# A change to a kernel

A Trainium2 kernel in raw Bass. Each change is traced through the code before it is run; then its result is given, and at the end why.

## The inputs

From the reference program:

~~~python
D_MODEL = 2048
BATCH = 1
SEQ = 256
DEPTH = 2
N_MIXERS = 4
EPS = 1e-6
SSM_D_INNER = 2 * D_MODEL
SSM_HEAD_DIM = 64
SSM_N_HEADS = SSM_D_INNER // SSM_HEAD_DIM
SSM_N_GROUPS = 8
SSM_HEADS_PER_GROUP = SSM_N_HEADS // SSM_N_GROUPS
SSM_D_STATE = 128
SSM_CONV = 4
SSM_CHUNK = 128
SSM_CONV_DIM = SSM_D_INNER + 2 * SSM_N_GROUPS * SSM_D_STATE
SSM_IN_DIM = SSM_D_INNER + SSM_CONV_DIM + SSM_N_HEADS
NSA_N_HEADS = 16
NSA_HEAD_DIM = D_MODEL // NSA_N_HEADS
NSA_KV_GROUPS = 4
NSA_HEADS_PER_GROUP = NSA_N_HEADS // NSA_KV_GROUPS
NSA_KV_DIM = NSA_KV_GROUPS * NSA_HEAD_DIM
NSA_CMP_STRIDE = 16
NSA_CMP_BLOCK = 2 * NSA_CMP_STRIDE
NSA_CMP_HIDDEN = 256
NSA_SEL_BLOCK = 64
NSA_TOP_N = 16
NSA_WINDOW = 512
NSA_Q_BLOCK = 32
NSA_IN_DIM = NSA_N_HEADS * NSA_HEAD_DIM + 6 * NSA_KV_DIM + 3 * NSA_N_HEADS
NSA_FORCE = 1e4
GDN_QK_HEADS = 16
GDN_V_HEADS = 32
GDN_HEAD_DIM = 128
GDN_KEY_DIM = GDN_QK_HEADS * GDN_HEAD_DIM
GDN_VAL_DIM = GDN_V_HEADS * GDN_HEAD_DIM
GDN_CONV = 4
~~~

The reference program's inputs, by name, type and shape:

~~~text
x: float32 [1, 256, 2048]
mix_norm: float32 [2, 2048]
ffn_norm: float32 [2, 2048]
ssm_w_in: float32 [1, 2048, 10304]
ssm_conv_w: float32 [1, 4, 6144]
ssm_conv_b: float32 [1, 6144]
ssm_dt_bias: float32 [1, 64]
ssm_a_log: float32 [1, 64]
ssm_d: float32 [1, 64]
ssm_norm: float32 [1, 4096]
ssm_w_out: float32 [1, 4096, 2048]
nsa_w_in: float32 [1, 2048, 5168]
nsa_q_norm: float32 [1, 128]
nsa_k_norm: float32 [1, 128]
nsa_cmp_pos: float32 [1, 32, 128]
nsa_cmp_k_w1: float32 [1, 4096, 256]
nsa_cmp_k_w2: float32 [1, 256, 128]
nsa_cmp_v_w1: float32 [1, 4096, 256]
nsa_cmp_v_w2: float32 [1, 256, 128]
nsa_w_out: float32 [1, 2048, 2048]
gdn_w_in: float32 [0, 2048, 12352]
gdn_conv_w: float32 [0, 4, 8192]
gdn_a_log: float32 [0, 32]
gdn_dt_bias: float32 [0, 32]
gdn_norm: float32 [0, 128]
gdn_w_out: float32 [0, 4096, 2048]
sgu_w_in: float32 [0, 2048, 8192]
sgu_norm: float32 [0, 4096]
sgu_w_s: float32 [0, 16, 128, 128]
sgu_b_s: float32 [0, 16, 128]
sgu_w_out: float32 [0, 4096, 2048]
ffn_w_gu: float32 [2, 2048, 11264]
ffn_conv_w: float32 [2, 3, 5632]
ffn_conv_b: float32 [2, 5632]
ffn_w_down: float32 [2, 5632, 2048]
~~~

## The kernel

This version passes the check below. Parts that the changes do not touch are left out, as marked.

~~~python
from contextlib import ExitStack
import numpy as np
import concourse.bass as bass
from concourse import mybir
P = 128
T = 256
L = 128
D_TILES = 2048 // P
RING = 4
UNIT = 8
WARM = 16
EPS = 1e-6
# ... lines 13 to 16 left out
HEADS = GROUPS * GH
S_TILES = XT_G * GROUPS
FFN_TILES = 5632 // P
KVG = 4
HPG = 4
NCMP = T // 16 - 1
CMP_L = 32
CMP_N = 2 * KVG * NCMP
KVS_ORDER = [0, 1, 2, 3, 8, 9, 10, 11, 4, 5, 6, 7, 12, 13, 14, 15]
CMP_GAPS = [3, 4, 5, 5, 6, 7, 8, 8, 9, 10, 11, 11, 12, 13, 14, 14]
# ... lines 27 to 32 stand in the diff
ALU = mybir.AluOpType
AX = mybir.AxisListType
UNITS_OF = {16: [8, 8], 32: [8, 8, 8, 8], 44: [8, 7, 7, 8, 7, 7]}
CONST = {}
# ... lines 37 to 44 left out
class Phase:
    def __init__(self, before, blocks, tiles, dram, first_tile=0, per_body=2, banks=None, together=1, first_banks=None):
        self.unit0 = before.unit0 + before.units if before else 0
        self.tile0 = before.tile0 + before.tiles if before else 0
        self.blocks, self.tiles, self.dram, self.first = blocks, tiles, dram, first_tile
# ... lines 50 to 62 left out
    def plan(self, i):
        return self.first_order if isinstance(i, int) and i == 0 else self.order
    def ends(self, i):
        return {v: k for v, (k, c) in enumerate(self.plan(i)) if c == len(self.cuts) - 1}
class Woven(Phase):
    def __init__(self, before, blocks, tiles, dram, tile_order, gaps, inner):
        super().__init__(before, blocks, tiles, dram, 0, tiles)
        self.tile_order, self.inner = tile_order, inner
        self.order, at = [], 0
        for k in range(tiles):
            self.order += [(k, 0), (k, 1)]
            for _ in range(gaps.count(k)):
                self.order.append((None, at))
                at += 1
# ... lines 77 to 82 left out
    def source(self, v):
        k, c = self.order[v]
        n = UNIT * P
        if k is None:
            part = slice(c % 8 * n // 2, (c % 8 + 1) * n // 2)
            return self.inner[c // 8 * 2:c // 8 * 2 + 2, :, part].rearrange("m p n -> p m n")
        return self.dram[self.tile_order[k], :, c * n:(c + 1) * n]
def trunk(nc, x_in, consts_in, head_in, w_ssm_in, w_ssm_out, w_gu0, w_gu1, w_down0, w_down1, w_nsa_in,
# ... lines 91 to 106 left out
    ctx = ExitStack()
    with ctx:
        def sb(name, shape, dt=F32, on=None):
            return (on or ctx).enter_context(nc.sbuf_tensor(name, shape, dt))
        def sem(name):
            return ctx.enter_context(nc.semaphore(name))
# ... lines 113 to 119 left out
        ident = sb("ident", [P, P])
# ... lines 121 to 154 left out
        with ExitStack() as st:
            with ExitStack() as st2:
                cin = [sb(f"cin{i}", [P, CMP_L * CMP_N], F32R, st2) for i in range(2)]
            o_nsa = sb("o_nsa", [P, D_TILES, 2 * T], F32R, st)
            kv = sb("kv", [P, 24, T], F32, st)
            q = sb("q", [P, D_TILES, T], F32, st)
            chid = sb("chid", [P, 4, KVG * NCMP], F32, st)
            w2 = sb("w2", [P, 4, P], F32, st)
            kvt = sb("kvt", [P, KVG, 4, P], F32, st)
# ... lines 164 to 175 stand in the diff
            nm = sb("nm", [P, HPG, 6], F32, st)
            den = sb("den", [P, HPG, 6], F32, st)
            cf = sb("cf", [P, HPG, 6], F32, st)
            cin_f = [q[:, 8 * i:8 * i + 8].rearrange("p a t -> p (a t)")[:, 0:CMP_L * KVG * NCMP].rearrange(
                "p (l g n) -> p l g n", l=CMP_L, g=KVG) for i in range(2)]
            ksq = [q[:, 2 * n:2 * n + 2].rearrange("p a t -> p (a t)") for n in range(4)]
            kcsq = q[:, 8, 0:KVG * NCMP]
            halves = [q[0:CMP_N, 9 + i] for i in range(2)]
            fold = sb("fold", [P, KVG * NCMP], F32, st)
            krs = sb("krs", [P, 4 * KVG], F32, st)
            kdiag = q[:, 0:8].rearrange("p a t -> p (a t)").rearrange("p (n k) -> p n k", k=L)
            keys = [kc[:, 0:2, NCMP:], kc[:, 2:4, NCMP:], kv[:, 16:18], kv[:, 18:20]]
            krc = sb("krc", [P, KVG * NCMP], F32, st)
            q_st, qsq = q[:, 0:HPG], q[:, HPG:2 * HPG]
            prs = [pr2[:, 0], pr2[:, 1], q[:, 13:16].rearrange("p a t -> p (a t)").rearrange("p (b n) -> p b n", b=2)]
            pts = [kv[:, 8:12].rearrange("p (b a) t -> p b (a t)", b=2), q[:, 9:13].rearrange("p (b a) t -> p b (a t)", b=2)]
            v_st = kv[:, 6:8].rearrange("p a t -> p (a t)")
        ps = [ctx.enter_context(nc.psum_tensor(f"ps{i}", [P, 2 * T], F32)) for i in range(8)]
        def bank(p, i, k):
            if p.first_banks and isinstance(i, int) and i == 0:
                return ps[p.first_banks[k]]
            return ps[p.banks[k % len(p.banks)]]
        cum_dram = nc.dram_tensor("cum_scratch", (HEADS, T), F32, kind="Internal").ap()
        raw_landed = [sem(f"raw_landed{i}") for i in range(RING)]
# ... lines 200 to 229 left out
        h_formed, hid_rounded, hid_ready = sem("h_formed"), sem("hid_rounded"), sem("hid_ready")
        w2_landed, cin_formed, cin_rounded, cin_ready = sem("w2_landed"), sem("cin_formed"), sem("cin_rounded"), sem("cin_ready")
# ... lines 232 to 237 stand in the diff
        gexp_ready, gsig_step, gt_done, gt_ready = sem("gexp_ready"), sem("gsig_step"), sem("gt_done"), sem("gt_ready")
        qsq_ready, qss_done, qstd_ready, rq_step = sem("qsq_ready"), sem("qss_done"), sem("qstd_ready"), sem("rq_step")
        floor_set, mask_zero, mask_ready = sem("floor_set"), sem("mask_zero"), sem("mask_ready")
        cmp_masked, cmp_max = sem("cmp_masked"), sem("cmp_max")
        staged, scores_done, masked, nm_ready, exp_done = sem("staged"), sem("scores_done"), sem("masked"), sem("nm_ready"), sem("exp_done")
        den_step, cf_ready, probs_ready, turned_p, pt0_ready = sem("den_step"), sem("cf_ready"), sem("probs_ready"), sem("turned_p"), sem("pt0_ready")
        o_done, pt1_ready, o_rounded, o_ready = sem("o_done"), sem("pt1_ready"), sem("o_rounded"), sem("o_ready")
# ... lines 245 to 261 left out
        def norm_weight(n, m):
            at = CONST["ffn_norm" if n % 2 else "mix_norm"] + n // 2 * D_TILES
            return cst[:, bass.ds(m + at, 1)]
        EARLY_UNITS, LATE_UNITS = [0, 1, 4, 7], [4, 5, 6, 7]
        def is_body(i, n):
            return isinstance(i, int) and i == n
        OPENING = [(0, 0), (1, 0), (0, 1), (1, 1)]
        def q_bodies(eng, body, attend):
            body(0)
            body(1)
            with eng.Fori(2, KVG) as g:
                body(g)
            for v in range(8):
                attend(KVG - 1, v)
        block = ctx.enter_context(nc.Block())
        @block.sync
        def _(sp):
            def load(p):
                def body(i):
                    for v in range(p.body):
                        w = p.unit0 + v + i * p.body
                        slot = (p.unit0 + v) % RING
                        if not isinstance(w, int) or w >= RING:
# ... lines 285 to 290 left out
                        if is_body(w, 1) or is_body(w, 2):
# ... lines 292 to 307 left out
        def _(act):
# ... lines 309 to 311 left out
            def round_unit(c, n, i=0, step=0):
# ... lines 313 to 318 left out
                act.activation(w_hi[:, slot, 0:n * P], raw[:, slot, 0:n * P], ACT.Copy).then_inc(unit_rounded, 1)
            def take_cross(p, i, k, n=T):
# ... lines 321 to 325 left out
                act.activation(cross[:, (p.tile0 + k) % 2, 0:n], bank(p, i, k)[:, n:2 * n], ACT.Copy).then_inc(cross_copied, 1)
# ... lines 327 to 339 left out
            for k in range(4):
                act.wait_ge(xy_ready, k + 1)
                act.activation(xn[:, 4 * k:4 * k + 4, 0:T], xy[k][:], ACT.Copy).then_inc(xn_rounded, 1)
# ... lines 343 to 354 left out
            def conv_first(p, g, k, c):
# ... lines 356 to 358 left out
                act.activation(cv[:], xpad[:, 3:3 + T], ACT.Identity, scale=cst[:, bass.ds(n * 4 + (CONST["ssm_conv_w"] + 3), 1)],
                               bias=cst[:, bass.ds(n + CONST["ssm_conv_b"], 1)]).then_inc(conv_begun, 1)
# ... lines 361 to 372 left out
            def scan_sbt(g):
                act.wait_ge(turned, g + 1)
                act.activation(sbt[:], ps[4][:, 0:3 * L], ACT.Copy).then_inc(sbt_ready, 1)
# ... lines 376 to 385 left out
            def scan_state(g):
                act.wait_ge(state_done, g + 1)
                act.activation(xw[:], ps[4][:], ACT.Copy).then_inc(state_ready, 1)
# ... lines 389 to 394 left out
            def scan_round(g):
                act.wait_ge(yn_ready, g + 1)
                act.activation(y_ssm[:, bass.ds(g * XT_G, XT_G), 0:T], yz[:], ACT.Copy).then_inc(y_rounded, 1)
            def ssm_body(g, nxt, scan=True):
                p = ph["ssm"]
                for v in range(p.body):
# ... lines 401 to 416 left out
                    elif v == 10:
                        act.wait_ge(cum_ready, 2)
                        act.activation(wcum[0:HEADS, 6], wcum[0:HEADS, 5], ACT.Copy, scale=-1.0).then_inc(ncum_ready, 1)
                        act.activation(wcum[0:HEADS, 7, 0], wcum[0:HEADS, 5, 0], ACT.Exp, scale=-1.0,
                                       bias=wcum[0:HEADS, 5, 0, L - 1:L]).then_inc(wend_ready, 1)
                    elif v == 14:
                        act.wait_ge(tk_formed, 1)
                        act.activation(tk[:], ps[3][:, 0:5 * HEADS].rearrange("p (a h) -> p a h", a=5), ACT.Copy).then_inc(tk_ready, 1)
# ... lines 425 to 438 left out
            def weighted(n, m, p):
                act.wait_ge(tile_out, p.tile0 + 1 + m)
                act.activation(xn[:, bass.ds(m, 1), 0:T], resid[:, bass.ds(m, 1)], ACT.Copy, scale=norm_weight(n, m)).then_inc(xn_rounded, 1)
# ... lines 442 to 457 left out
            def ffn(l, p_gu, p_down):
                def body(j, nxt):
                    jj = j + l * FFN_TILES
                    gate_at = 2 if is_body(j, 0) else 1
                    for v in range(4):
# ... lines 463 to 467 left out
                        if v == gate_at + 1:
                            act.wait_ge(tile_out, p_gu.tile0 + 1 + 2 * j)
                            act.wait_ge(gate_act, jj)
                            act.activation(gcv[:], gpad[:, 2:2 + T], ACT.Identity,
                                           scale=cst[:, bass.ds(j * 3 + (CONST["ffn_conv_w"] + 3 * l * FFN_TILES + 2), 1)],
                                           bias=cst[:, bass.ds(j + (CONST["ffn_conv_b"] + l * FFN_TILES), 1)]).then_inc(gconv_begun, 1)
# ... lines 474 to 477 left out
                        if v == 3:
                            take_cross(p_gu, j, 1)
                            act.wait_ge(h_formed, jj + 1)
                            act.activation(hid[:, bass.ds(j, 1), 0:T], up[:].rearrange("p (o t) -> p o t", o=1), ACT.Copy).then_inc(hid_rounded, 1)
# ... lines 482 to 485 left out
            def plain_tiles(p, body_extra=None):
                def body(i, nxt):
                    for v in range(p.body):
                        round_unit(p.unit0 + RING + v, nxt[v], i, p.body)
                        if v == 2 and p is ph["kvc"] and is_body(i, 0):
# ... lines 491 to 499 left out
            def cin_round(i):
                act.wait_ge(cin_formed, i + 1)
                act.activation(cin[i][:, 0:CMP_L * CMP_N].rearrange("p (l n) -> p l n", l=CMP_L)[:, :, 0:KVG * NCMP],
                               cin_f[i].rearrange("p l g n -> p l (g n)"), ACT.Copy).then_inc(cin_rounded, 1)
# ... lines 504 to 507 left out
            def key_std():
                act.wait_ge(kss_done, 1)
                act.activation(krs[:], ps[6][:, 0:4 * KVG], ACT.Sqrt, scale=1.0 / P, bias=eps[:, 0:1]).then_inc(kstd_ready, 1)
            def cmp_copy(i):
                act.wait_ge(unit_used, p.unit0 + p.inner_at[8 * i + 7] + 1)
                act.wait_ge(cin_ready, 2)
                act.activation(halves[i], ps[7][0:CMP_N, 0:T], ACT.Copy).then_inc(cmp_copied, 1)
# ... lines 515 to 518 left out
            def values_turned(g):
                act.wait_ge(vt_done, g + 1)
                act.activation(kvt[:, g].rearrange("p a d -> p (a d)"), ps[2 + g][:], ACT.Copy).then_inc(vt_ready, 1)
# ... lines 522 to 535 left out
            def exps(G, h):
                u = h % 3
                act.wait_ge(nm_ready, G * HPG + (h + 1))
                for b in range(3):
                    for c in range(2):
                        rows = prc[:, u, c, 0:NCMP] if b == 0 else prs[u][:, b - 1, 0:L] if c == 0 else prs[u][:, b - 1, L:3 * L]
                        last = act.activation(rows, rows, ACT.Exp, scale=rq[:, c, h:h + 1],
                                              bias=nm[:, h, 2 * b + c:2 * b + c + 1], accum_out=den[:, h, 2 * b + c:2 * b + c + 1])
                last.then_inc(exp_done, 1)
# ... lines 545 to 551 stand in the diff
                               ACT.Copy).then_inc(o_rounded, 1)
            def attend(G, v):
                if v == 0:
                    act.wait_ge(qss_done, G + 1)
                    act.wait_ge(exp_done, HPG * G)
                    act.activation(rq[:], ps[6][:, 0:2 * HPG].rearrange("p (c h) -> p c h", c=2), ACT.Sqrt,
                                   bias=eps[:, 1:2]).then_inc(qstd_ready, 1)
                if 3 <= v <= 6:
                    pt0_copy(G, v - 3)
                if 1 <= v <= 4:
                    exps(G, v - 1)
                if v >= 5:
                    o_round(G, v - 5)
                if v == 7:
                    o_round(G, 3)
            def q_body(g):
                p = ph["q"]
                for v in range(p.body):
                    round_unit(p.unit0 + RING + v, UNIT, g, p.body)
                    if v % 2:
                        take_cross(p, g, v // 2)
                    if not is_body(g, 0):
                        attend(g - 1, v)
                    elif v == 0:
# ... lines 576 to 580 left out
                    elif v == 2:
                        values_turned(3)
                        act.wait_ge(kcmp_done, 1)
                        act.activation(kcsq, ps[6][:, 0:KVG * NCMP], ACT.Square).then_inc(ksq_ready, 1)
                    elif v == 4:
                        act.wait_ge(kss_done, 2)
                        act.activation(krc[:], ps[6][:, P:P + KVG * NCMP], ACT.Sqrt, scale=1.0 / P,
                                       bias=eps[:, 0:1]).then_inc(kstd_ready, 1)
            def last_attend(G, v):
                attend(G, v)
                if v in LATE_UNITS:
                    round_unit(ph["nsa_out"].unit0 + RING + LATE_UNITS.index(v), UNIT)
            q_bodies(act, q_body, last_attend)
            out_tiles(ph["nsa_out"], 3)
            ffn(1, ph["gu1"], ph["down1"])
        @block.tensor
        def _(pe):
            def gemm_unit(p, i, v, x, n=T):
                k, cut = p.plan(i)[v]
                k0, slot = sum(p.cuts[:cut]), (p.unit0 + v) % RING
# ... lines 601 to 603 left out
                if p.first_banks and is_body(i, 1):
                    pe.wait_ge(tile_out, p.tile0)
                elif cut == 0 and not (p.first_banks and is_body(i, 0)) and (not isinstance(i, int) or t + i * p.per_body >= before):
# ... lines 607 to 609 left out
            def blocks(acc, x, kbs, slot, n_blocks, n=T, quarters=False):
                for b, kb in enumerate(kbs):
                    cols = slice(b * P, (b + 1) * P)
# ... lines 613 to 615 left out
                    mm = pe.matmul(acc[:, 0:2 * n], w_hi[:, slot, cols], x[:, kb, 0:2 * n], start=False, stop=(kb == n_blocks - 1),
                                   skip_group_check=True)
                mm.then_inc(unit_used, 1)
            def cmp_unit(p, v, u):
# ... lines 620 to 625 left out
                for b in range(4):
                    l = u % 8 * 4 + b
                    rows = cin[i][:, l * CMP_N:(l + 1) * CMP_N]
                    hi, lo = (w[:, slot].rearrange("p (m n) -> p m n", m=2)[:, :, b * P:(b + 1) * P] for w in (w_hi, w_lo))
                    pe.matmul(acc, rows, hi, start=(l == 0), stop=False)
                    mm = pe.matmul(acc, rows, lo, start=False, stop=(l == CMP_L - 1))
                mm.then_inc(unit_used, 1)
            def cmp_fold(i):
# ... lines 634 to 637 left out
                for f in range(2):
                    mm = pe.matmul(ps[FOLD_BANK[i]][:, f * KVG * NCMP:(f + 1) * KVG * NCMP], halves[i][:, f * P:(f + 1) * P],
                                   fold[0:CMP_N], start=True, stop=True)
                mm.then_inc(cmp_folded, 1)
# ... lines 642 to 662 left out
            for c in range(4):
                pe.wait_ge(xsq_ready, c + 1)
                for m in range(4):
                    mm = pe.matmul(ps[2][:, 0:T], ones[:], xsq[c][:, m], start=(c + m == 0), stop=(c + m == 6))
            mm.then_inc(ssum_done, 1)
# ... lines 668 to 674 left out
            def turn_dt():
                pe.wait_ge(ncum_ready, 1)
                pe.wait_ge(wend_ready, 1)
                for a, src in enumerate((wcum[0:HEADS, 4, 0], wcum[0:HEADS, 4, 1], wcum[0:HEADS, 6, 0], wcum[0:HEADS, 6, 1],
                                         wcum[0:HEADS, 7, 0])):
                    mm = pe.transpose(ps[3][:, a * HEADS:(a + 1) * HEADS], src, ident[0:HEADS, 0:HEADS])
                mm.then_inc(tk_formed, 1)
            def scan_turn(g):
# ... lines 683 to 687 left out
                for c in range(2):
                    cut = slice(c * L, (c + 1) * L)
# ... lines 690 to 692 left out
                pe.transpose(ps[4][:, 2 * L:3 * L], bc[:, 0, 0:L], ident[:]).then_inc(turned, 1)
# ... lines 694 to 697 left out
            def scan_y(g):
# ... lines 699 to 701 left out
                for h in range(GH):
# ... lines 703 to 706 left out
                    mm = pe.matmul(y[:, L:T], xw[:, xh], cex[:, h], start=False, stop=True)
                mm.then_inc(y_done, 1)
# ... lines 709 to 754 left out
            def key_sums():
                pe.wait_ge(ksq_ready, 4)
                for a in range(4 * KVG):
                    mm = pe.matmul(ps[6][:, a:a + 1], ksq[a // 4][:, (a % 4) * L:(a % 4 + 1) * L], ones[:, 0:1], start=True, stop=True)
                mm.then_inc(kss_done, 1)
# ... lines 760 to 764 left out
            def turn_values(g):
                pe.wait_ge(tile_out, ph["kvs"].tile0 + 12 + g + 1)
                pe.wait_ge(k_ready, g + 1)
                for a in range(4):
                    tile = (12, 20)[a // 2] + g
                    mm = pe.transpose(ps[2 + g][:, a * P:(a + 1) * P], kv[:, tile, (a % 2) * L:(a % 2 + 1) * L], ident[:])
                mm.then_inc(vt_done, 1)
# ... lines 772 to 782 left out
            def compressed():
                pe.wait_ge(w2_landed, 16)
                pe.wait_ge(chid_ready, 2)
                for m in range(2):
                    mm = pe.matmul(ps[6][:, 0:KVG * NCMP], w2[:, m], chid[:, m], start=(m == 0), stop=(m == 1))
                mm.then_inc(kcmp_done, 1)
                for g in range(KVG):
                    for m in range(2):
                        mm = pe.matmul(ps[7][0:NCMP, g * P:(g + 1) * P], chid[:, 2 + m, g * NCMP:(g + 1) * NCMP], w2[:, 2 + m],
                                       start=(m == 0), stop=(m == 1))
                mm.then_inc(vcmp_done, 1)
            def turn_gates():
                pe.wait_ge(gexp_ready, 1)
                pe.wait_ge(vcmp_out, 1)
                for c in range(2):
                    mm = pe.transpose(ps[7][:, c * 48:(c + 1) * 48], gate[0:48, c * L:(c + 1) * L], ident[0:48, 0:48])
                mm.then_inc(gt_done, 1)
            kvf, kcf = kv[:].rearrange("p a t -> p (a t)"), kc[:].rearrange("p g n -> p (g n)")
            def query_sums(G):
                pe.wait_ge(qsq_ready, HPG * (G + 1))
                pe.wait_ge(pt0_ready, HPG * G)
                for h in range(HPG):
                    for c in range(2):
                        a = c * HPG + h
                        mm = pe.matmul(ps[6][:, a:a + 1], qsq[:, h, c * L:(c + 1) * L], ones[:, 0:1], start=True, stop=True)
                mm.then_inc(qss_done, 1)
            def scores(G, h):
                pe.wait_ge(masked, G * HPG + h)
                pe.wait_ge(tile_out, ph["q"].tile0 + (h + 1) + G * HPG)
                n = NCMP + L
                pe.matmul(ps[2][:, 0:n], q_st[:, h, 0:L], kcf[:, bass.ds(G * (NCMP + T), n)], start=True, stop=True)
                pe.matmul(ps[2][:, n:n + NCMP + T], q_st[:, h, L:T], kcf[:, bass.ds(G * (NCMP + T), NCMP + T)], start=True, stop=True)
                pe.matmul(ps[3][:, 0:L], q_st[:, h, 0:L], kvf[:, bass.ds((G + 16) * T, L)], start=True, stop=True)
                mm = pe.matmul(ps[3][:, L:3 * L], q_st[:, h, L:T], kvf[:, bass.ds((G + 16) * T, T)], start=True, stop=True)
                mm.then_inc(scores_done, 1)
            def turn_probs(G, h):
                u = h % 3
                pe.wait_ge(probs_ready, G * HPG + (h + 1))
                pe.wait_ge(pt0_ready, G * HPG + h)
# ... lines 822 to 829 stand in the diff
                pe.wait_ge(staged, G + 1)
                pe.wait_ge(pt0_ready, G * HPG + (h + 1))
                pe.wait_ge(pt1_ready, G * HPG + (h + 1))
                if not isinstance(G, int) or G * HPG + h >= 2:
                    pe.wait_ge(o_ready, G * HPG + (h - 1))
# ... lines 835 to 842 stand in the diff
                if v < 4:
                    scores(G, v)
                if v == 0:
# ... lines 846 to 848 left out
            def q_body(g):
                if is_body(g, 1):
                    pe.wait_ge(k_ready, 5)
                for v in range(ph["q"].body):
                    gemm_unit(ph["q"], g, v, xn)
                    if not is_body(g, 0):
# ... lines 855 to 861 left out
                    elif v == 3:
                        pe.wait_ge(ksq_ready, 5)
                        pe.matmul(ps[6][:, P:P + KVG * NCMP], ones[:], kcsq, start=True, stop=True).then_inc(kss_done, 1)
                    elif v == 5:
                        turn_gates()
            def last_attend(G, v):
                attend(G, v)
                if v == 0:
                    pe.wait_ge(o_ready, UNIT)
                if v == EARLY_UNITS[2]:
                    pe.wait_ge(masked, D_TILES)
                if v in EARLY_UNITS:
                    gemm_unit(ph["nsa_out"], 0, EARLY_UNITS.index(v), o_nsa)
            q_bodies(pe, q_body, last_attend)
            pe.wait_ge(o_ready, D_TILES)
            for v in range(RING, ph["nsa_out"].body):
                gemm_unit(ph["nsa_out"], 0, v, o_nsa)
            spacer(4, kv[:, 16])
            gemm(ph["nsa_out"], o_nsa, first=1)
            ffn(1, ph["gu1"], ph["down1"])
        @block.vector
        def _(dve):
            TT, TS, STT = dve.tensor_tensor, dve.tensor_scalar, dve.scalar_tensor_tensor
            def split_unit(c, n, i=0, step=0):
# ... lines 886 to 889 left out
                TT(w_lo[:, slot, 0:n * P], raw[:, slot, 0:n * P], w_hi[:, slot, 0:n * P].bitcast(F32), ALU.subtract).then_inc(unit_split, 1)
            def tile_sum(p, i, k, dst, n=T):
                dve.wait_ge(cross_copied, p.tile0 + k + 1 + i * p.per_body)
                summed = TT(dst, bank(p, i, k)[:, 0:n], cross[:, (p.tile0 + k) % 2, 0:n], ALU.add)
                if p.tile0 in SCALED:
                    summed.then_inc(raw_sum, 1)
                    dve.wait_ge(raw_sum, SCALED[p.tile0] + k + 1 + i * p.per_body)
                    TT(dst, dst, rstd[:] if len(dst.shape) == 2 else rstd[:].unsqueeze(1), ALU.mult).then_inc(tile_out, 1)
# ... lines 898 to 906 left out
            def scaled(k):
                TT(xy[k][:], xg[k][:], rstd[:].unsqueeze(1).broadcast_to([P, 4, T]), ALU.mult).then_inc(xy_ready, 1)
            def rest(k):
                dve.wait_ge(xn_rounded, k + 1)
                TT(xn[:, 4 * k:4 * k + 4, T:2 * T], xy[k][:], xn[:, 4 * k:4 * k + 4, 0:T].bitcast(F32), ALU.subtract).then_inc(xn_ready, 1)
# ... lines 912 to 967 left out
            def conv_tap_of(g, k, j):
# ... lines 969 to 973 left out
                STT(cv[:], xpad[:, j:j + T], cst[:, bass.ds(n * 4 + (CONST["ssm_conv_w"] + j), 1)], cv[:], ALU.mult, ALU.add).then_inc(conv_tap, 1)
            def per_head(a, g):
                return tk[:, a, bass.ds(g * GH, GH)].unsqueeze(2).broadcast_to([P, GH, HD])
            def scan_xdt(g):
# ... lines 978 to 984 left out
                TT(xw[:].rearrange("p (h d) -> p h d", h=GH), xdt[:, 0].rearrange("p (h d) -> p h d", h=GH), per_head(4, g), ALU.mult).then_inc(xw_ready, 1)
# ... lines 986 to 991 left out
            def scan_yz(g):
# ... lines 993 to 1000 left out
                TT(yz[:], yz[:], sz[:], ALU.mult).then_inc(yz_step, 1)
# ... lines 1002 to 1008 left out
            def scan_rest(g):
                dve.wait_ge(y_rounded, g + 1)
                TT(y_ssm[:, bass.ds(g * XT_G, XT_G), T:2 * T], yz[:], y_ssm[:, bass.ds(g * XT_G, XT_G), 0:T].bitcast(F32), ALU.subtract).then_inc(y_ready, 1)
# ... lines 1012 to 1044 left out
            def weighted_rest(n, m):
                flat = lambda a: a.rearrange("p o t -> p (o t)")
                dve.wait_ge(xn_rounded, XN_READY[n] - D_TILES + 1 + m)
                STT(flat(xn[:, bass.ds(m, 1), T:2 * T]), flat(resid[:, bass.ds(m, 1)]), norm_weight(n, m),
                    flat(xn[:, bass.ds(m, 1), 0:T]).bitcast(F32), ALU.mult, ALU.subtract).then_inc(xn_ready, 1)
            def out_tiles(p, n):
                def body(i, nxt):
                    for v in range(p.body):
# ... lines 1053 to 1060 left out
                        if v in p.ends(i):
# ... lines 1062 to 1064 left out
                            row = resid[:, bass.ds(m, 1)].rearrange("p o t -> p (o t)")
                            dve.wait_ge(cross_copied, p.tile0 + k + 1 + i * p.per_body)
                            TT(row, row, cross[:, t], ALU.add).then_inc(resid_step, 1)
                            dve.wait_ge(resid_step, RESID[p.tile0] + k + 1 + i * p.per_body)
                            TT(row, bank(p, i, k)[:, 0:T], row, ALU.add).then_inc(tile_out, 1)
# ... lines 1070 to 1073 left out
            def ffn(l, p_gu, p_down):
                dve.memset(gpad[:, 0:2], 0.0).then_inc(gpad_set, 1)
                dve.wait_ge(gpad_set, l + 1)
                def body(j, nxt):
                    jj = j + l * FFN_TILES
                    gate_at = 2 if is_body(j, 0) else 1
                    for v in range(4):
# ... lines 1081 to 1093 left out
                        if v == 3:
# ... lines 1095 to 1098 left out
                            TT(up[:], up[:], gact[:], ALU.mult).then_inc(h_formed, 1)
                            dve.wait_ge(hid_rounded, jj + 1)
                            row = hid[:, bass.ds(j, 1)].rearrange("p o t -> p (o t)")
                            TT(row[:, T:2 * T], up[:], row[:, 0:T].bitcast(F32), ALU.subtract).then_inc(hid_ready, 1)
# ... lines 1103 to 1106 left out
            def plain_tiles(p, dst):
                def body(i, nxt):
                    for v in range(p.body):
                        split_unit(p.unit0 + RING + v, nxt[v], i, p.body)
                        if v == 2 and p is ph["kvc"] and is_body(i, 0):
# ... lines 1112 to 1115 left out
            plain_tiles(ph["kvc"], lambda m: kv[:, bass.ds(m, 1)].rearrange("p o t -> p (o t)"))
            plain_tiles(ph["gates"], lambda m: gate[:])
            TT(kqn[:], col("k_norm"), col("q_norm"), ALU.mult).then_inc(kqn_ready, 1)
            def cin_form(i, g):
                dve.wait_ge(tile_out, ph["kvc"].tile0 + 8)
                for half in range(2):
                    a = CONST["pos"] + 16 * half
                    last = TT(cin_f[i][:, 16 * half:16 * half + 16, g],
                              kv[:, 4 * i + g].rearrange("p (n l) -> p l n", l=16)[:, :, half:half + NCMP],
                              cst[:, a:a + 16].unsqueeze(2).broadcast_to([P, 16, NCMP]), ALU.add)
                if g == KVG - 1:
                    last.then_inc(cin_formed, 1)
            def cin_rest(i):
                n = KVG * NCMP
                both = cin[i][:, 0:CMP_L * CMP_N].rearrange("p (l n) -> p l n", l=CMP_L)
                dve.wait_ge(cin_rounded, i + 1)
                TT(both[:, :, n:2 * n], cin_f[i].rearrange("p l g n -> p l (g n)"), both[:, :, 0:n].bitcast(F32), ALU.subtract).then_inc(cin_ready, 1)
# ... lines 1133 to 1140 left out
            def key_diagonals(half):
                a = slice(2 * KVG * half, 2 * KVG * (half + 1))
                TT(kdiag[:, a], ident[:].unsqueeze(1).broadcast_to([P, 2 * KVG, L]), krs[:, a].unsqueeze(2).broadcast_to([P, 2 * KVG, L]),
                   ALU.mult).then_inc(kdiag_ready, 1)
            p = ph["kvs"]
            for v in range(p.body):
                split_unit(p.unit0 + RING + v, UNIT)
                if v in p.ends(0):
                    k = p.ends(0)[v]
                    tile_sum(p, 0, k, kc[:, KVS_ORDER[k], NCMP:] if KVS_ORDER[k] < KVG else kv[:, 8 + KVS_ORDER[k]])
# ... lines 1151 to 1162 left out
            def mask(G, h):
                u = h % 3
                dve.wait_ge(scores_done, G * HPG + (h + 1))
                dve.wait_ge(turned_p, G * HPG + h // 3)
                TT(prc[:, u, :, 0:NCMP], ps[2][:, 0:2 * (NCMP + L)].rearrange("p (c n) -> p c n", c=2)[:, :, 0:NCMP], mskc[:], ALU.add).then_inc(cmp_masked, 1)
                for b in range(2):
                    for c, cut in enumerate((slice(0, L), slice(L, 3 * L))):
                        at = cut.start + (0 if b else (c + 1) * NCMP)
                        last = dve.tensor_tensor_reduce(prs[u][:, b, cut], ps[2 + b][:, at:at + (c + 1) * L], msk[:, cut], 1.0, NEG,
# ... lines 1172 to 1178 stand in the diff
                    dve.wait_ge(qstd_ready, G + 1)
                    dve.reciprocal(rq[:], rq[:]).then_inc(rq_step, 1)
                dve.wait_ge(rq_step, G + 1)
                STT(nm[:, h].rearrange("p (b c) -> p b c", b=3), mx[:, h].rearrange("p (b c) -> p b c", b=3), -1.0,
                    rq[:, :, h:h + 1].rearrange("p c o -> p o c").broadcast_to([P, 3, 2]), ALU.mult, ALU.mult).then_inc(nm_ready, 1)
            def normalise(G, h):
                u = h % 3
                H = G * HPG + h
# ... lines 1187 to 1191 left out
                TT(cf[:, h].rearrange("p (b c) -> p b c", b=3), den[:, h].rearrange("p (b c) -> p b c", b=3),
                   gate_t[:].rearrange("p c (b h) -> p b c h", b=3)[:, :, :, bass.ds(H, 1)].rearrange("p b c o -> p b (c o)"),
# ... lines 1194 to 1196 left out
                TT(prc[:, u, :, 0:NCMP], prc[:, u, :, 0:NCMP], cf[:, h, 0:2].unsqueeze(2).broadcast_to([P, 2, NCMP]), ALU.mult)
                for c, cut in enumerate((slice(0, L), slice(L, 3 * L))):
                    rows = prs[u][:, :, cut]
                    last = TT(rows, rows, by_c[:, 1:3, c:c + 1].broadcast_to([P, 2, (c + 1) * L]), ALU.mult)
# ... lines 1201 to 1208 stand in the diff
                TT(row[:, T:2 * T], ps[4 + h % 2][:, 0:T], row[:, 0:T].bitcast(F32), ALU.subtract).then_inc(o_ready, 1)
            def attend(G, v):
                if 3 <= v <= 6:
                    pt1_copy(G, v - 3)
                if v < 4:
                    mask(G, v)
                if 1 <= v <= 4:
                    normalise(G, v - 1)
                if v >= 5:
                    o_rest(G, v - 5)
                if v == 7:
                    o_rest(G, 3)
            def q_body(g):
                p = ph["q"]
                for v in range(p.body):
                    split_unit(p.unit0 + RING + v, UNIT, g, p.body)
                    if v % 2:
                        if is_body(g, 0):
                            dve.wait_ge(kbc_done, 4)
                        else:
                            dve.wait_ge(scores_done, (g - 1) * HPG + (v // 2 + 1))
                        tile_sum(p, g, v // 2, q_st[:, v // 2])
                    if not is_body(g, 0):
# ... lines 1232 to 1238 stand in the diff
                        dve.wait_ge(krs_ready, 2)
                        by_group = [a.rearrange("p (g n) -> p g n", g=KVG) for a in (ps[6][:, 0:KVG * NCMP], krc[:])]
                        STT(kc[:, :, 0:NCMP], by_group[0], kqn[:], by_group[1], ALU.mult, ALU.mult).then_inc(k_ready, 1)
                    elif v == 6:
# ... lines 1243 to 1245 left out
                        dve.reciprocal(gate_t[:], gate_t[:]).then_inc(gt_ready, 1)
                        dve.wait_ge(mask_ready, 1)
                        dve.wait_ge(gt_ready, 1)
                        dve.memset(prc[:], FLOOR).then_inc(floor_set, 1)
                        dve.wait_ge(floor_set, 1)
            def last_attend(G, v):
                attend(G, v)
                if v in LATE_UNITS:
                    split_unit(ph["nsa_out"].unit0 + RING + LATE_UNITS.index(v), UNIT)
            q_bodies(dve, q_body, last_attend)
            out_tiles(ph["nsa_out"], 3)
            ffn(1, ph["gu1"], ph["down1"])
        @block.gpsimd
        def _(pool):
            pool.memset(ones[:], 1.0).then_inc(ones_set, 1)
            pool.memset(ident[:], 0.0).then_inc(ident_zero, 1)
            pool.wait_ge(ident_zero, 1)
            pool.affine_select(out=ident[:], in_=ident[:], compare_op=ALU.not_equal, fill=1.0, base=0, pattern=[[-1, P]],
                               channel_multiplier=1).then_inc(ident_set, 1)
            def stream_squares(n, p):
                def ready(m):
                    pool.wait_ge(tile_out, p.tile0 + 1 + m)
                def add(m):
                    ready(m)
                    row = resid[:, bass.ds(m, 1)].rearrange("p o t -> p (o t)")
                    pool.wait_ge(ssq_step, D_TILES * (n - 1) + m)
                    pool.tensor_tensor(psq[:], row, row, ALU.mult).then_inc(sq_formed, 1)
# ... lines 1273 to 1287 left out
            def scan(g):
                pool.wait_ge(y_done, g)
                pool.dma_start(wcum[:].rearrange("p h c l -> p h (c l)"), cum_dram[bass.ds(g * GH, GH), :].partition_broadcast(P)).then_inc(cum_landed, 16)
                pool.dma_start(cex[:], cum_dram[bass.ds(g * GH, GH), L:T].partition_broadcast(P)).then_inc(cum_landed, 16)
                if not is_body(g, 0):
# ... lines 1293 to 1296 left out
                pool.tensor_tensor(yz[:], xf[:], cst[:, bass.ds(g * XT_G + CONST["ssm_d"], XT_G)].unsqueeze(2).broadcast_to([P, XT_G, T]),
# ... lines 1298 to 1319 left out
            pool.affine_select(out=fold[:], in_=fold[:], compare_op=ALU.not_equal, fill=1.0, base=0, pattern=[[-1, KVG * NCMP]],
                               channel_multiplier=1).then_inc(fold_half, 1)
            pool.wait_ge(fold_half, 1)
            pool.affine_select(out=fold[:], in_=fold[:], compare_op=ALU.not_equal, fill=1.0, base=-KVG * NCMP, pattern=[[-1, KVG * NCMP]],
                               channel_multiplier=1).then_inc(fold_set, 1)
            pool.wait_ge(kbc_done, 4)
            def stage(G):
                pool.wait_ge(o_done, G * HPG)
                pool.tensor_copy(v_st, kvt[:, bass.ds(G, 1)].rearrange("p o a d -> p (o a d)"))
                pool.tensor_copy(vcs[:], vcn[:, bass.ds(G, 1)].rearrange("p o d -> p (o d)")).then_inc(staged, 1)
            def query_squares(g):
                for h in range(HPG):
# ... lines 1332 to 1339 stand in the diff
            with pool.Fori(2, KVG) as g:
                stage(g - 1)
                query_squares(g)
            stage(KVG - 1)
# ... lines 1344 to 1352 left out
def kernel(**inputs):
# ... lines 1354 to 1361 left out
    for g in range(GROUPS):
        xs = slice(x_at + g * XT_G * P, x_at + (g + 1) * XT_G * P)
# ... lines 1364 to 1403 left out
~~~

## The check

Each version is built for the chip and then run in the instruction-level simulator with its race detector on. The run must end, and the outputs must be finite and agree with the reference within bounds. A version can fail by a data race, a semaphore race, a deadlock, NaN or inf, wrong values, a read of memory that it has not written, or a refusal by the build. The simulator fills memory that was never written with NaN and refuses most reads of bytes that still belong to an earlier tile. The race detector takes semaphore waits and drains, with what follows from them, as order. Queue order serves between TensorE's matmuls and transposes, except in the row-tile case below; on another engine it does not order a compute instruction's write after an earlier compute instruction's read, whatever the distance. It also counts as data races, when nothing orders them, two engines on one PSUM bank and 32-partition quadrant, reads included; two matmuls from different row tiles of one tiling mode into one bank and quadrant; and two Pool instructions in which different Q7 cores both read or both write the same 16 partitions, the cores being counted from each operand's start partition. A wait on an engine's compute instruction covers its earlier compute instructions. Most reads of SBUF or PSUM bytes last written under another tensor's name are refused, padding included.

## Change 1, to the kernel above

~~~diff
--- before.py
+++ after.py
@@ -27,6 +27,7 @@
 FOLD_BANK = [2, 6]
 NEG = -1e30
 FLOOR = -1e20
+ROWS = 32
 F32 = mybir.dt.float32
 F32R = mybir.dt.float32r
 ACT = mybir.ActivationFunctionType
@@ -164,12 +165,12 @@
             gate = sb("gate", [P, T], F32, st)
             gate_t = sb("gate_t", [P, 2, 48], F32, st)
             kc = sb("kc", [P, KVG, NCMP + T], F32, st)
-            vcn = sb("vcn", [NCMP, KVG, P], F32, st)
-            vcs = sb("vcs", [NCMP, P], F32, st)
+            vcn = sb("vcn", [ROWS + NCMP, KVG, P], F32, st)
+            vcs = sb("vcs", [ROWS + NCMP, P], F32, st)
             rq = sb("rq", [P, 2, HPG], F32, st)
             kqn = sb("kqn", [P, 1], F32, st)
             pr2 = sb("pr2", [P, 2, 2, 3 * L], F32, st)
-            prc = sb("prc", [P, 3, 2, NCMP + 1], F32, st)
+            prc = sb("prc", [P, 3, 2, ROWS], F32, st)
             msk = sb("msk", [P, 3 * L], F32, st)
             mskc = sb("mskc", [P, 2, NCMP], F32, st)
             mx = sb("mx", [P, HPG, 6], F32, st)
@@ -232,6 +233,7 @@
         chid_ready, cmp_copied, cmp_folded = sem("chid_ready"), sem("cmp_copied"), sem("cmp_folded")
         fold_zero, fold_half, fold_set = sem("fold_zero"), sem("fold_half"), sem("fold_set")
         kcmp_done, vcmp_done, kcmp_out, vcmp_out = sem("kcmp_done"), sem("vcmp_done"), sem("kcmp_out"), sem("vcmp_out")
+        vcmp_moved, vcn_zero = sem("vcmp_moved"), sem("vcn_zero")
         kdiag_ready, kbc_done = sem("kdiag_ready"), sem("kbc_done")
         ksq_ready, kss_done, kstd_ready, krs_ready, k_ready = sem("ksq_ready"), sem("kss_done"), sem("kstd_ready"), sem("krs_ready"), sem("k_ready")
         kqn_ready, vt_done, vt_ready = sem("kqn_ready"), sem("vt_done"), sem("vt_ready")
@@ -545,7 +547,7 @@
             def pt0_copy(G, h):
                 act.wait_ge(turned_p, G * HPG + (h + 1))
                 act.activation(pts[h % 2][:, 0, 0:3 * L], ps[6][:, 0:3 * L], ACT.Copy)
-                act.activation(pts[h % 2][0:NCMP, 0, 3 * L:4 * L], ps[6][0:NCMP, 3 * L:4 * L], ACT.Copy).then_inc(pt0_ready, 1)
+                act.activation(pts[h % 2][0:ROWS + NCMP, 0, 3 * L:4 * L], ps[6][0:ROWS + NCMP, 3 * L:4 * L], ACT.Copy).then_inc(pt0_ready, 1)
             def o_round(G, h):
                 act.wait_ge(o_done, G * HPG + (h + 1))
                 act.activation(o_nsa[:, bass.ds(G * HPG + h, 1), 0:T], ps[4 + h % 2][:, 0:T].rearrange("p (o t) -> p o t", o=1),
@@ -822,8 +824,9 @@
                 pe.wait_ge(pt1_ready, G * HPG + h)
                 for b in range(2):
                     for a in range(3):
-                        pe.transpose(ps[6 + b][:, a * L:(a + 1) * L], prs[u][:, b, a * L:(a + 1) * L], ident[:])
-                    mm = pe.transpose(ps[6 + b][0:NCMP, 3 * L:4 * L], prc[:, u, b, 0:NCMP], ident[:])
+                        mm = pe.transpose(ps[6 + b][:, a * L:(a + 1) * L], prs[u][:, b, a * L:(a + 1) * L], ident[:])
+                    if b == 0:
+                        pe.transpose(ps[6][0:ROWS + NCMP, 3 * L:4 * L], prc[:, u].rearrange("p c n -> p (c n)")[:, 0:ROWS + NCMP], ident[:])
                 mm.then_inc(turned_p, 1)
             def outputs(G, h):
                 o, pth = ps[4 + h % 2], pts[h % 2]
@@ -835,8 +838,10 @@
                 for b in range(2):
                     pe.matmul(o[:, 0:T], v_st[:, 2 * b * P:(2 * b + 1) * P], pth[:, b, 0:T], start=(b == 0), stop=False)
                     pe.matmul(o[:, L:T], v_st[:, (2 * b + 1) * P:(2 * b + 2) * P], pth[:, b, T:3 * L], start=False, stop=False)
-                pe.matmul(o[:, 0:T].rearrange("p (c l) -> p c l", c=2), vcs[:], pth[0:NCMP, :, 3 * L:4 * L], start=False,
-                          stop=True).then_inc(o_done, 1)
+                for c in range(2):
+                    at = slice(c * ROWS, c * ROWS + NCMP)
+                    mm = pe.matmul(o[:, c * L:(c + 1) * L], vcs[at], pth[at, 0, 3 * L:4 * L], start=False, stop=(c == 1))
+                mm.then_inc(o_done, 1)
             def attend(G, v):
                 if 3 <= v <= 6:
                     turn_probs(G, v - 3)
@@ -1172,7 +1177,7 @@
                                                         ALU.add, ALU.max, mx[:, h, 2 * b + 2 + c:2 * b + 3 + c])
                 last.then_inc(masked, 1)
                 dve.wait_ge(cmp_masked, G * HPG + (h + 1))
-                dve.tensor_reduce(mx[:, h, 0:2], prc[:, u], AX.X, ALU.max).then_inc(cmp_max, 1)
+                dve.tensor_reduce(mx[:, h, 0:2], prc[:, u, :, 0:NCMP + 1], AX.X, ALU.max).then_inc(cmp_max, 1)
                 dve.wait_ge(cmp_max, G * HPG + (h + 1))
                 dve.wait_ge(masked, G * HPG + (h + 1))
                 if h == 0:
@@ -1201,8 +1206,7 @@
                 last.then_inc(probs_ready, 1)
             def pt1_copy(G, h):
                 dve.wait_ge(turned_p, G * HPG + (h + 1))
-                dve.tensor_copy(pts[h % 2][:, 1, 0:3 * L], ps[7][:, 0:3 * L])
-                dve.tensor_copy(pts[h % 2][0:NCMP, 1, 3 * L:4 * L], ps[7][0:NCMP, 3 * L:4 * L]).then_inc(pt1_ready, 1)
+                dve.tensor_copy(pts[h % 2][:, 1, 0:3 * L], ps[7][:, 0:3 * L]).then_inc(pt1_ready, 1)
             def o_rest(G, h):
                 dve.wait_ge(o_rounded, G * HPG + (h + 1))
                 row = o_nsa[:, bass.ds(G * HPG + h, 1)].rearrange("p o t -> p (o t)")
@@ -1232,7 +1236,8 @@
                         attend(g - 1, v)
                     elif v == 3:
                         dve.wait_ge(vcmp_done, 1)
-                        dve.tensor_copy(vcn[:].rearrange("p g d -> p (g d)"), ps[7][0:NCMP, :]).then_inc(vcmp_out, 1)
+                        dve.wait_ge(vcn_zero, 1)
+                        dve.tensor_copy(vcn[0:NCMP].rearrange("p g d -> p (g d)"), ps[7][0:NCMP, :]).then_inc(vcmp_out, 1)
                     elif v == 5:
                         dve.wait_ge(kstd_ready, 2)
                         dve.reciprocal(krc[:], krc[:]).then_inc(krs_ready, 1)
@@ -1332,8 +1337,11 @@
                     pool.wait_ge(tile_out, ph["q"].tile0 + (h + 1) + g * HPG)
                     pool.wait_ge(qss_done, g)
                     pool.tensor_tensor(qsq[:, h], q_st[:, h], q_st[:, h], ALU.mult).then_inc(qsq_ready, 1)
+            pool.memset(vcn[:], 0.0).then_inc(vcn_zero, 1)
             query_squares(0)
             pool.wait_ge(vcmp_out, 1)
+            pool.dma_start(vcn[ROWS:ROWS + NCMP], vcn[0:NCMP]).then_inc(vcmp_moved, 16)
+            pool.wait_ge(vcmp_moved, 16)
             pool.wait_ge(vt_ready, 4)
             stage(0)
             query_squares(1)
~~~

### Trace

1. The hunks in order.
 - `ROWS = 32` is a new constant.
 - `vcn` and `vcs` grow from 15 to 47 partitions. `prc` goes from `[P, 3, 2, 16]` to `[P, 3, 2, 32]`.
 - Semaphores `vcmp_moved` and `vcn_zero` are new.
 - `pt0_copy` copies 47 rows of `ps[6]` columns 384:512 into `pts[h % 2][0:47, 0, 384:512]`.
 - `turn_probs` makes one transpose of 47 columns of `prc[:, u]` into `ps[6]`, in place of two of 15 columns into `ps[6]` and `ps[7]`. `turned_p` now rides on the last `ps[7]` transpose.
 - `outputs` replaces one matmul over both chunks by two, on partitions 0:15 and 32:47, into bank 4 or 5.
 - `mask` reduces `prc[:, u, :, 0:16]`.
 - `pt1_copy` loses its second copy.
 - The DVE copy into `vcn` waits on `vcn_zero` and writes rows 0:15.
 - Pool adds a memset of `vcn`, a DMA from rows 0:15 to rows 32:47, and a wait.

2. Space. `vcn` and `vcs` keep their 2048 and 512 bytes per partition. `prc` goes from 96 to 192 words, which is 384 bytes more. The full total cannot be formed because the allocations at 121 to 154 are left out, and the growth is small.

3. Who fills the `prc` padding? `dve.memset(prc[:], FLOOR)` covers all 32 columns of every slot before any attend. `mask`, `exps` and `normalise` write only `0:NCMP`, so columns 15:32 remain -1e20. The reduce over 16 columns sees 15 scores and one FLOOR, as before. Flattening `prc[:, u]` puts chunk 0 at columns 0:15, padding at 15:32 and chunk 1 at 32:47. `[0:ROWS + NCMP]` is 0:47, so both chunks are taken. Output row m depends only on input column m, so the -1e20 values fill rows 15:32 and spill into no other row. They are finite.

4. Does `turned_p` cover the merged transpose? For b = 0 the order is three transposes into `ps[6]`, then the merged one. For b = 1 there are three into `ps[7]`, and the last one increments. The PSUM page of the Trainium skill says MATMULs start and complete in program order, so the increment follows the merged transpose. All these have K = 128, so there is no second row tile. The transpose reads slot u after `probs_ready` at G*4+h+1, and the mask that reuses slot 0 at h = 3 waits `turned_p` at G*4+1. That closes the reuse.

5. Copies out. ACT waits `turned_p` G*4+h+1 and reads rows 0:47 of `ps[6]`, all written by the merged transpose. It is still the one evacuating engine on that bank, and DVE reads only `ps[7]`. The destination is fp32 SBUF starting at partition 0. Chunk 1 of `pts` columns 384:512 is no longer written; does anything read it? The b matmuls read `pth[:, b, 0:T]` and `T:3 * L`, ending at 384, and the compressed matmuls read index 0 only. Nothing reads it.

6. `vcn`. Pool passes `pool.wait_ge(kbc_done, 4)`, then memsets rows 0:47 and increments `vcn_zero` to 1. DVE waits for 1, copies rows 0:15 from `ps[7]`, and increments `vcmp_out`. Pool waits for that before the DMA, so DMA source and destination both follow the finished memset by way of DVE. The DMA is HBM-free, SBUF to SBUF, both sides stepping partitions in dim 0 with equal shapes `[15, 4, 128]`. Its increment of 16 is met by `pool.wait_ge(vcmp_moved, 16)` before `stage(0)`. Could this cycle? DVE at q body 0, v = 3 needs `vcn_zero`, which Pool gives before `query_squares(0)`, and so before any wait on q tiles. There is no cycle here. `turn_gates` on PE waits `vcmp_out`, which still comes.

7. `stage(G)` copies `vcn[:, G]` to `vcs[:]`, 47 partitions. Rows 15:32 are zeros from the memset, so no unwritten byte is read. The overwrite of `vcs` waits `o_done` at G*4, with `o_done` now on the c = 1 matmul. For G = 1 that is 4, four heads of group 0.

8. `outputs`, for G = 0, h = 0. Bank `ps[4]` gets the b = 0 matmul with start=True over columns 0:256, then three more K = 128 matmuls. Then:
 - c = 0: `vcs[0:15]`, `pth[0:15, 0, 384:512]`, output columns 0:128.
 - c = 1: `vcs[32:47]`, `pth[32:47, 0, 384:512]`, output columns 128:256.
 The arithmetic holds: the bits for 0:256 were set by the first matmul, so both add, and row 32+j of `vcs` is key j. Both operands of c = 1 start at partition 32, which is a legal row position.

9. Is the order between the two safe? The TensorE page says the row of the tile position comes from where the operands start in SBUF. With K = 15, c = 0 sits in the 32-row tile at 0 and c = 1 in the 32-row tile at 32. These are different row tiles of one tiling mode. Both outputs are `o[:, ...]` with M = 128, so they touch all four quadrants of one 2 KiB bank. Disjoint columns do not help. The PSUM page says two TensorE writes from different row tiles of one mode into one bank and quadrant collide, at four or more fp32 columns per matmul with an error; here each has 128.

10. Does anything separate them? The loop body is `mm = pe.matmul(...)` twice in a row. No increment follows c = 0 and no wait precedes c = 1; `mm.then_inc(o_done, 1)` comes only after both. Queue order does not count across row tiles of one tiling mode that write one bank and quadrant. So the pair is unordered for every G and h, with h even in bank 4 and h odd in bank 5. The old single matmul used partitions 0:15 only, so it had no such pair.

11. One doubt about step 9: the pair shares a mode only if c = 0, starting at partition 0 with K = 15, is placed as a 32-row tile and not as the full array. The printed lines give no explicit tile, and K = 15 fits a 32-row one. If it were taken as full-array, the version would have correct values and probably pass.

12. Weighing. The padding, the `vcn` move, the semaphores and the copies all close. What remains is the pair of matmuls in `outputs`, from row tiles 0 and 32 into one bank and quadrants, met at the first head on every schedule. No earlier fault was found. The forecast is a data race reported on `ps[4]` between those two TensorE writes.

Verdict before the run: it fails with a data race (chance of passing: 14 in 100).

### Result

The version failed with a data race.

~~~text
PsumBankConflict: PSUM bank conflict (core 0): PE WRITE(ps4) and the earlier PE WRITE(ps4) both use PSUM bank 4, partitions 0-31, and nothing orders them: the earlier instruction is PE instruction #9440 and engine PE is only synchronized with PE instructions through #9408. PSUM collision: two Tensor Engine matmuls from different row tiles (stationary operands at SBUF partitions 0 and 32, tiling mode 32x128) write the same PSUM bank quadrant (partitions 0-127 and 0-127) without ordering. The PE array runs different row tiles of one tiling mode concurrently; on trn2 this is NRT error 1004 (PSUM_COLLISION) at 4 or more fp32 columns per matmul and silently wrong sums at 1-2 columns.
Prior Instruction I-8732 :  PE Matmult out=[dt.float32@ps4_set:[[512, 128], [1, 128]]] in=[dt.float32@kv_set+2432:[[6144, 15], [1, 128]], dt.float32@vcs_set:[[128, 15], [1, 128]]] start_tensor_calc=False stop_tensor_calc=False tile_size=(32, 128) tile_position=(0, 0) 
Current Instruction I-8733 :  PE Matmult out=[dt.float32@ps4_set+128:[[512, 128], [1, 128]]] in=[dt.float32@kv_set+199040:[[6144, 15], [1, 128]], dt.float32@vcs_set+4096:[[128, 15], [1, 128]]] start_tensor_calc=False stop_tensor_calc=True tile_size=(32, 128) tile_position=(32, 0)  update:S[o_done]++1
~~~

## Trying a fix

Steps 9 and 10 found this. Instructions I-8732 and I-8733 are the c = 0 and c = 1 matmuls on `vcs[at]`, at tile positions (0, 0) and (32, 0). The mode 32x128 settles step 11. A completion wait between them can supply the order; `o_done` can stay on c = 1.

~~~diff
--- before.py
+++ after.py
@@ -234,5 +234,5 @@
         fold_zero, fold_half, fold_set = sem("fold_zero"), sem("fold_half"), sem("fold_set")
         kcmp_done, vcmp_done, kcmp_out, vcmp_out = sem("kcmp_done"), sem("vcmp_done"), sem("kcmp_out"), sem("vcmp_out")
-        vcmp_moved, vcn_zero = sem("vcmp_moved"), sem("vcn_zero")
+        vcmp_moved, vcn_zero, chunk_done = sem("vcmp_moved"), sem("vcn_zero"), sem("chunk_done")
         kdiag_ready, kbc_done = sem("kdiag_ready"), sem("kbc_done")
         ksq_ready, kss_done, kstd_ready, krs_ready, k_ready = sem("ksq_ready"), sem("kss_done"), sem("kstd_ready"), sem("krs_ready"), sem("k_ready")
@@ -841,6 +841,8 @@
                 for c in range(2):
                     at = slice(c * ROWS, c * ROWS + NCMP)
+                    if c == 1:
+                        pe.wait_ge(chunk_done, G * HPG + (h + 1))
                     mm = pe.matmul(o[:, c * L:(c + 1) * L], vcs[at], pth[at, 0, 3 * L:4 * L], start=False, stop=(c == 1))
-                mm.then_inc(o_done, 1)
+                    mm.then_inc(o_done if c == 1 else chunk_done, 1)
             def attend(G, v):
                 if 3 <= v <= 6:
~~~

The c = 0 matmul raises a new semaphore once per head, and c = 1 waits for `G * HPG + (h + 1)`, so the two row tiles no longer meet. Each next increment follows the previous wait on PE, so the count cannot race or deadlock. Head H + 2, on the same bank, already waits for `o_ready`. One more semaphore must fit the budget. A fault hidden in later heads remains possible, but the counts and layout close. Chance of passing: 88 in 100.

The patched version passed the check.

The pass confirms that a completion wait between the two matmuls ends the conflict, that it closes without deadlock and that the check finds no other fault; the patched version was not run on a chip. The patch cures the fault, since PE now holds c = 1 until c = 0 has completed. The merged transpose and the dropped copy stay.

## Why change 1 failed

The check's text and the PSUM page decide the case: queue order does not serve between TensorE writes from different row tiles of one mode into one bank and quadrant, even at disjoint columns. Before change 1 one matmul on partitions 0:15 took both chunks, so it used one row tile.

A chip would be harmed too: the PSUM page measured error 1004 for such pairs at 4 or more columns, and each matmul here has 128. This kernel on a chip was not run.

The trace in hindsight. The forecast was right, and steps 9 and 10 decided it. The message settles the doubt of step 11 and confirms the reach over all four quadrants and the first bank, 4. The space check in step 2 rested on left-out allocations. The closures in steps 3 to 7 concern lines that the patched version leaves unchanged, except the line that raises `o_done`, which still rides on the c = 1 matmul; that version passed.

To carry over. When a matmul is split so that its short-K operands start at different 32-partition offsets, check whether the pieces are different row tiles of one tiling mode that write one PSUM bank and quadrant with no wait between them. Disjoint columns and TensorE queue order do not make that safe; a wait on the first piece's completion does, and so do separate banks.
